# A change to a kernel

A Trainium2 kernel in Tile. Each change is traced through the code before it is run; then its result is given, and at the end why.

## The inputs

From the reference program:

~~~python
D_MODEL = 1024
BATCH = 1
SEQ = 1024
DEPTH = 1
CHUNK = 64
CONV_DIM = D_MODEL // 2
CONV_WIDTH = 31
N_HEADS = 8
HEAD_DIM = 64
ATT_DIM = N_HEADS * HEAD_DIM
QBLOCK = 128
D_FF = ((8 * D_MODEL + 3 * 256 - 1) // (3 * 256)) * 256
EPS = 1e-6
IN_COLS = 2 * CONV_DIM + 3 * ATT_DIM + 2 * D_MODEL
kernel_name = "hybrid_conformer_conv_stickbreaking_block"
_drawn_inputs = setup_inputs
def setup_inputs(seed: int = 0) -> dict:
    key = jax.random.key(seed)
    ks = jax.random.split(key, 20)
    f32 = jnp.float32
    def w(k, shape, fan_in):
        return jax.random.normal(k, shape, f32) * (fan_in ** -0.5)
    def gain(k, n):
        return 1.0 + 0.05 * jax.random.normal(k, (n,), f32)
    def bias(k, n):
        return 0.02 * jax.random.normal(k, (n,), f32)
    return {
        'x': jax.random.normal(ks[0], (BATCH, SEQ, D_MODEL), f32),
        'norm_mix_pre': gain(ks[1], D_MODEL),
        'w_in': w(ks[2], (D_MODEL, IN_COLS), D_MODEL),
        'conv_dw_w': w(ks[3], (CONV_WIDTH, CONV_DIM), CONV_WIDTH),
        'conv_dw_b': bias(ks[4], CONV_DIM),
        'conv_ln_g': gain(ks[5], CONV_DIM),
        'conv_ln_b': bias(ks[6], CONV_DIM),
        'w_conv_branch': w(ks[7], (CONV_DIM, D_MODEL), CONV_DIM),
        'b_conv_branch': bias(ks[8], D_MODEL),
        'w_att_branch': w(ks[9], (ATT_DIM, D_MODEL), ATT_DIM),
        'w_out': w(ks[10], (D_MODEL, D_MODEL), D_MODEL),
        'norm_mix_post': gain(ks[11], D_MODEL),
        'norm_ffn_pre': gain(ks[12], D_MODEL),
        'w_ffn_up': w(ks[13], (D_MODEL, 2 * D_FF), D_MODEL),
        'w_ffn_down': w(ks[14], (D_FF, D_MODEL), D_FF),
        'norm_ffn_post': gain(ks[15], D_MODEL),
    }
def setup_inputs(seed=0):
    import zlib
    import numpy as np
    out = dict(_drawn_inputs(seed))
    spreads = {}
    factors = {'conv_ln_b': 4.867, 'b_conv_branch': 3.19}
    for name, (base, spread) in spreads.items():
        noise = np.random.default_rng([zlib.crc32(name.encode()), seed]).standard_normal(out[name].shape)
        drawn = base * np.exp(spread * noise) if base else spread * noise
        out[name] = __import__('jax').numpy.asarray(drawn.astype(out[name].dtype))
    for name, factor in factors.items():
        out[name] = (out[name] * factor).astype(out[name].dtype)
    return out
~~~

## The kernel

This version passes the check below. Parts that the changes do not touch are left out, as marked.

~~~python
from contextlib import ExitStack
import concourse.bass as bass
import concourse.tile as tile
from concourse import mybir
from concourse._compat import with_exitstack
F32 = mybir.dt.float32
F32R = mybir.dt.float32r
BF16 = mybir.dt.bfloat16
AF = mybir.ActivationFunctionType
ALU = mybir.AluOpType
PSUM = bass.MemoryType.PSUM
DRAM = bass.MemoryType.DRAM
P = 128
S = 1024
D = 1024
NT = S // P
NK = D // P
HALF = 512
CONV_W = 31
NCB = 4
# ... lines 21 to 27 stand in the diff
QSCALE = 0.125
ROOT = 1.0 / 32.0
VG, VF, VLG, VLB, VDB, VBB = 0, 8, 16, 20, 24, 28
NVEC = 36
@with_exitstack
def layer_kernel(ctx, tc, x, vecs, dww, gains, ident_d, mask_d, wv, wi, wbr, wo, wu, wd, out):
    nc = tc.nc
    PE, V, A, G, SP = nc.tensor, nc.vector, nc.scalar, nc.gpsimd, nc.sync
    def pool(name, bufs=1, **kw):
        return tc.tile_pool(name=name, bufs=bufs, reuse_waits="tile", **kw)
    const = ctx.enter_context(pool("const"))
    smp = ctx.enter_context(pool("smp"))
    wst = ctx.enter_context(pool("wst"))
    big_ctx = ExitStack()
    big = big_ctx.enter_context(pool("big"))
    work_ctx = ExitStack()
    work = work_ctx.enter_context(pool("work"))
    drp = ctx.enter_context(tc.tile_pool(name="drp", bufs=1, space=DRAM))
    x1d = drp.tile([S, D], F32, name="x1d")
# ... lines 47 to 51 left out
    hH = big.tile([P, NK, S], F32R, name="hH")
    hL = big.tile([P, NK, S], F32R, name="hL")
    def load_w(src, pl=None, bufs=2, n=1024, sub=None):
        pl = pl or wst
        raw = wst.tile([P, 1024], F32, name="wraw", tag="wraw", bufs=2)[:, 0:n]
        SP.dma_start(out=raw, in_=src)
        wh = pl.tile([P, n], F32R, name="wh", tag="wh", bufs=bufs)
        wl = pl.tile([P, n], F32R, name="wl", tag="wl", bufs=bufs)
        A.activation(out=wh, in_=raw, func=AF.Copy)
        (sub or G).tensor_tensor(out=wl, in0=raw, in1=wh.bitcast(F32), op=ALU.subtract)
        return wh, wl
    def mm3(ps, steps, first=True, last=True):
        n = len(steps)
        for j, (lh, ll, rh, rl) in enumerate(steps):
            PE.matmul(ps, lhsT=lh, rhs=rh, start=(first and j == 0), stop=False)
            PE.matmul(ps, lhsT=lh, rhs=rl, start=False, stop=False)
        for j, (lh, ll, rh, rl) in enumerate(steps):
            PE.matmul(ps, lhsT=ll, rhs=rh, start=False, stop=(last and j == n - 1))
    def dense_T(w, c, ps, rhs=None, nk=NK):
        wh, wl = w
        cs = slice(c * HALF, (c + 1) * HALF)
        steps = []
# ... lines 74 to 78 left out
    def w4(nm):
        return work.tile([P, S + 32], F32, name=nm, tag="w4", bufs=3)
    def small(nm, n=1):
# ... lines 82 to 89 left out
        G.tensor_tensor(out=r, in0=v, in1=mhalf if n == 1 else mhalf.broadcast_to([P, n]), op=ALU.pow)
        return r
    def transpose_split(psp, tag, src, tb):
        for half in range(2):
            tp = psp.tile([P, 4, P], F32, name="tp", tag=tag)
# ... lines 95 to 108 left out
    def v_block(ws, tb):
        ps = psd.tile([P, HALF], F32, name="psv", tag="d")
        steps = []
        for k in range(NK):
            wh, wl = ws[k // 4]
# ... lines 114 to 121 left out
        src = ps[:, 0:256].rearrange("p (h d) -> p h d", d=64)
        A.activation(out=v[:, :, 0:64], in_=src, func=AF.Copy)
        V.tensor_tensor(out=v[:, :, 64:128], in0=src, in1=v[:, :, 0:64].bitcast(F32), op=ALU.subtract)
        return v
    vts = []
    with pool("prep") as pp:
# ... lines 128 to 133 left out
        def fetch(tb):
            xts[tb] = w4("xt")[:, 0:D]
            for cs in parts_of(tb):
                SP.dma_start(out=xts[tb][:, cs], in_=x[tb * P:(tb + 1) * P, cs])
            if tb == 0:
                SP.dma_start(out=ident, in_=ident_d)
                SP.dma_start(out=gpre, in_=gains[0:1, :].broadcast_to([P, D]))
        def pre(tb):
            if tb > 1:
                fetch(tb)
            xt = xts[tb]
            parts = parts_of(tb)
            junk = pp.tile([P, D], BF16, name="junk", tag="junk", bufs=1)
            sst = small("sst", 2)
# ... lines 148 to 156 left out
        wvt.append(load_w(wv[0, 0], pp, sub=V))
        pre(1)
        wvt.append(load_w(wv[0, 1], pp, sub=V))
        for tb in range(1, NT):
            if tb + 1 < NT:
                pre(tb + 1)
            transpose_split(psz, "z", xts[tb], tb)
            vts.append(v_block(wvt, tb - 1))
        vts.append(v_block(wvt, NT - 1))
    SP.dma_start(out=mask, in_=mask_d)
    SP.dma_start(out=vec, in_=vecs)
    SP.dma_start(out=dw, in_=dww)
    ap_ = att_ctx.enter_context(pool("attp"))
    att_raw = [arp.tile([P, S], F32, name=f"ar{p}", tag="ar", bufs=4) for p in range(4)]
    qfix = []
    for n in range(2):
        q = ap_.tile([P, HALF + 4], F32, name=f"qf{n}", tag=f"qf{n}")
        G.memset(q[:, HALF:HALF + 1], 1.0)
        qfix.append(q)
    qturn = [0]
    def k_tiles():
        return [ap_.tile([P, S], F32R, name="kst", tag="kq", bufs=6) for _ in range(2)]
    def k_chunk(w, ks, c):
        cs = slice(c * HALF, (c + 1) * HALF)
        ps = psd.tile([P, HALF], F32, name="psk", tag="d")
        dense_T(w, c, ps)
        for par in range(2):
            t = ks[par]
            r = slice(par * 64, par * 64 + 64)
            o = slice(64 - par * 64, 128 - par * 64)
            A.activation(out=t[r, cs], in_=ps[r, :], func=AF.Copy)
            V.tensor_tensor(out=t[o, cs], in0=ps[r, :], in1=t[r, cs].bitcast(F32), op=ALU.subtract)
    def q_tiles():
        return [ap_.tile([P, S], F32R, name="qh", tag="kq", bufs=6) for _ in range(2)], ap_.tile([P, S], F32R, name="ql", tag="ql", bufs=2)
    def q_chunk(w, qs, c):
        cs = slice(c * HALF, (c + 1) * HALF)
        ps = psd.tile([P, HALF], F32, name="psq", tag="d")
        dense_T(w, c, ps)
        qh, ql = qs
        for par in range(2):
            th = qh[par]
            r = slice(par * 64, par * 64 + 64)
# ... lines 199 to 205 stand in the diff
        r = slice(par * 64, par * 64 + 64)
        ts_ = slice(i * P, (i + 1) * P)
        nn = max(n, 256)
# ... lines 209 to 215 stand in the diff
        q = qfix[qturn[0] % len(qfix)]
        qturn[0] += 1
        R = ap_.tile([P, HALF + 8], F32, name="R", tag="R", bufs=RBUFS)
        A.activation(out=q[:, 0:n], in_=z[:, 0:n], func=AF.Sigmoid, scale=-1.0)
        A.activation(out=sg[:, 0:n], in_=z[:, 0:n], func=AF.Sigmoid)
        if diag:
            d = q[:, 0:n][:, ::-1]
            V.tensor_tensor_scan(out=R[:, 3:3 + n][:, ::-1], data0=d, data1=d, initial=1.0, op0=ALU.mult, op1=ALU.bypass)
            G.memset(R[:, 3 + n:4 + n], 0.0)
            V.tensor_tensor(out=R[:, 4:3 + n], in0=sg[:, 0:n - 1], in1=R[:, 4:3 + n], op=ALU.mult)
        else:
            d = q[:, 1:n + 1][:, ::-1]
            V.tensor_tensor_scan(out=R[:, 4:4 + n][:, ::-1], data0=d, data1=d, initial=carry, op0=ALU.mult, op1=ALU.bypass)
            G.tensor_tensor(out=R[:, 4:4 + n], in0=sg[:, 0:n], in1=R[:, 4:4 + n], op=ALU.mult)
        return R
    def rows_of(h, m, qk):
        rows = []
        for ii in range(2):
            i = 2 * m + ii
            n_all = (i + 1) * P
            if n_all > HALF:
                r1 = chunk(h % 2, qk, i, 1, n_all - HALF, True, None)
                r0 = chunk(h % 2, qk, i, 0, HALF, False, r1[:, 3:4])
                rows.append((r0, r1))
            else:
                rows.append((chunk(h % 2, qk, i, 0, n_all, True, None), None))
# ... lines 242 to 246 left out
    def av_step(h, m, b, aH, aL, vt):
# ... lines 248 to 251 left out
        for jj in range(2):
            j = 2 * b + jj
            PE.matmul(av, lhsT=vt[j][:, hh, :], rhs=aH[:, jj, :], start=(j == 0), stop=False)
            PE.matmul(av, lhsT=vt[j][:, hh, :], rhs=aL[:, jj, :], start=False, stop=(j == 2 * m + 1))
        if m % 2 == 1 and b == m:
            cs = slice((m // 2) * HALF, (m // 2 + 1) * HALF)
            o = slice((h % 2) * 64, (h % 2) * 64 + 64)
            tmp = ap_.tile([64, HALF], F32, name="avt", tag="avt", bufs=1)
            A.activation(out=tmp, in_=avs[0][64:128, :], func=AF.Copy)
            dst = att_raw[h // 2][o, cs].rearrange("p (u i q) -> p u i q", i=2, q=P)
            for ii in range(2):
                V.tensor_tensor(out=dst[:, :, ii, :], in0=halves(avs[0][0:64, :])[:, :, 1 - ii, :], in1=halves(tmp)[:, :, 1 - ii, :], op=ALU.add)
# ... lines 264 to 266 left out
    def weigh(h, m, rows, vt, mid=None):
        for b in range(m + 1):
            tp = pst.tile([P, 2, 2, P], F32, name="tpa", tag="tp")
            n = 3 if b == m else 4
            for jj in range(2):
                j = 2 * b + jj
                for ii in range(2):
                    if jj == 0 or ii == 1 or b < m:
                        src = rows[ii][j // 4]
                        o = 4 + (j % 4) * P
                        PE.transpose(out=tp[:, jj, 1 - ii, :], in_=src[:, o:o + P], identity=ident)
            aH = ap_.tile([P, 2, 256], F32R, name="aH", tag="aH", bufs=ABUFS)
            aL = ap_.tile([P, 2, 256], F32R, name="aL", tag="aL", bufs=ABUFS)
            flat = [t.rearrange("p a b -> p (a b)") for t in (aH, aL)]
            tpf = tp.rearrange("p a b c -> p (a b c)")[:, 0:n * P]
            A.activation(out=flat[0][:, 0:n * P], in_=tpf, func=AF.Copy)
            V.tensor_tensor(out=flat[1][:, 0:n * P], in0=tpf, in1=flat[0][:, 0:n * P].bitcast(F32), op=ALU.subtract)
            if n == 3:
                for t in flat:
                    G.memset(t[:, n * P:4 * P].bitcast(F32), 0.0)
            pend.append((h, m, b, aH, aL, vt))
            drain(1)
            if mid and b == 1:
                mid()
    fills = {}
    def at(idx, fn, *args):
        fills.setdefault(idx, []).append((fn, args))
    wts, pairs = {}, {}
    def load_pair(pr, what):
        wts[what] = load_w(wi[(12 if what == "k" else 8) + pr])
        if what == "k":
# ... lines 298 to 304 stand in the diff
        wts[f"v{kk}"] = load_w(wv[1, kk])
    def v2_block(tb):
        vts2.append(v_block([wts["v0"], wts["v1"]], tb))
    us = []
    def load_glu(cb, what):
        wts[what] = load_w(wi[{"g": 4, "a": 0, "t": 28}[what] + cb])
        if what == "g":
            u = w4("u")
            G.memset(u[:, 0:CONV_W - 1], 0.0)
            us.append(u)
    def glu_chunk(cb, what, c, bank):
        ps = bank("psg")
        dense_T(wts[what], c, ps)
        dst = us[cb][:, CONV_W - 1 + c * HALF:CONV_W - 1 + (c + 1) * HALF]
        if what == "g":
            A.activation(out=dst, in_=ps, func=AF.Sigmoid)
        else:
            V.tensor_tensor(out=dst, in0=ps, in1=dst, op=ALU.mult)
    def bank_d(nm):
        return psd.tile([P, HALF], F32, name=nm, tag="d")
# ... lines 325 to 331 left out
    for pr, (l0, l1, c0, c1, c2, c3) in ((1, (2, 3, 4, 6, 8, 9)), (2, (10, 11, 12, 13, 14, 15)), (3, (19, 20, 21, 23, 24, 25))):
        at(l0, load_pair, pr, "k")
        at(l1, load_pair, pr, "q")
        at(c0, pair_chunk, pr, "k", 0)
        at(c1, pair_chunk, pr, "q", 0)
        at(c2, pair_chunk, pr, "k", 1)
        at(c3, pair_chunk, pr, "q", 1)
# ... lines 339 to 341 left out
    for tb in range(NT):
# ... lines 343 to 357 left out
    for idx in range(4 * NH + 1):
# ... lines 359 to 364 left out
        if prev:
            mid = (lambda: glu_chunk(1, "a", 1, bank_d)) if cur is None else None
# ... lines 367 to 371 left out
    def bank(nm):
        return ps8.tile([P, HALF], F32, name=nm, tag="d")
    with pool("mix") as mp:
# ... lines 375 to 384 left out
        def dw_ops(cb):
# ... lines 386 to 388 left out
            def first():
# ... lines 390 to 397 left out
            ops = [(first, ())]
# ... lines 399 to 412 left out
        def att_split(pr):
            th = mp.tile([P, S], F32R, name="attH", tag="hl", bufs=8)
# ... lines 415 to 435 left out
        order = [("t", 0), ("t", 1), ("g", 2), ("a", 2), ("t", 2), ("g", 3), ("a", 3), ("t", 3), ("t", 4), ("t", 5), ("t", 6), ("t", 7)] + [("c", d) for d in range(NK)]
# ... lines 437 to 450 left out
        for pr in range(4):
# ... lines 452 to 455 left out
        for kind, j in order:
# ... lines 457 to 461 left out
            if kind == "t":
                w2 = next_branch()
                mg = mp.tile([P, S], F32, name="mg", tag="mg", bufs=8)
                for c in range(2):
                    cs = slice(c * HALF, (c + 1) * HALF)
# ... lines 467 to 496 left out
        for c in range(2):
            cs = slice(c * HALF, (c + 1) * HALF)
# ... lines 499 to 502 left out
        for cb in range(NCB):
            for c in range(2):
                cs = slice(c * HALF, (c + 1) * HALF)
# ... lines 506 to 511 left out
        V.tensor_tensor(out=sqs[3], in0=sqs[2], in1=sqs[3], op=ALU.add)
        V.tensor_tensor(out=sqs[3], in0=sqs[1], in1=sqs[3], op=ALU.add)
# ... lines 514 to 516 left out
        for tb in range(NT):
# ... lines 518 to 522 left out
        for cb in range(NCB):
            for c in range(2):
                cs = slice(c * HALF, (c + 1) * HALF)
# ... lines 526 to 530 left out
            V.tensor_tensor(out=sy, in0=accs[cb], in1=sy, op=ALU.mult)
            th = mp.tile([P, S], F32R, name="yH", tag="hl", bufs=8)
            tl = mp.tile([P, S], F32R, name="yL", tag="hl", bufs=8)
            A.activation(out=th, in_=sy, func=AF.Copy)
            V.tensor_tensor(out=tl, in0=sy, in1=th.bitcast(F32), op=ALU.subtract)
            yHL.append((th, tl))
        def conv_out(d):
            w2 = next_branch()
            for c in range(2):
                cs = slice(c * HALF, (c + 1) * HALF)
                pb = bank("pb")
                dense_T(w2, c, pb, yHL, 4)
                sgt = gates[d][c]
                V.scalar_tensor_tensor(out=sgt, in0=pb, scalar=vec[:, VBB + d:VBB + d + 1], in1=sgt, op0=ALU.add, op1=ALU.mult)
                V.tensor_tensor(out=merged[d][:, cs], in0=merged[d][:, cs], in1=sgt, op=ALU.add)
        def merge_split(d):
            for c in range(2):
                cs = slice(c * HALF, (c + 1) * HALF)
                A.activation(out=hH[:, d, cs], in_=merged[d][:, cs], func=AF.Copy)
                V.tensor_tensor(out=hL[:, d, cs], in0=merged[d][:, cs], in1=hH[:, d, cs].bitcast(F32), op=ALU.subtract)
# ... lines 551 to 554 left out
            gate_half(d, 1)
        for d in range(NK):
            conv_out(d)
            if d + ahead < NK:
                gate_half(d + ahead, 0)
                gate_half(d + ahead, 1)
                if d + ahead == NK - 1:
                    for k in range(2):
                        wos.append(load_w(wo[k]))
                    for dd in range(d + 1):
                        merge_split(dd)
            else:
                merge_split(d)
    mix_ctx.close()
    tctx = ExitStack()
# ... lines 570 to 578 stand in the diff
        tsl, es = slice(tb * P, (tb + 1) * P), slice(e * HALF, (e + 1) * HALF)
        for d in ds:
            PE.matmul(pb, lhsT=hH[:, d, tsl], rhs=wos[d][0][:, es], start=(d == 0), stop=False)
            PE.matmul(pb, lhsT=hL[:, d, tsl], rhs=wos[d][0][:, es], start=False, stop=False)
            PE.matmul(pb, lhsT=hH[:, d, tsl], rhs=wos[d][1][:, es], start=False, stop=(d == NK - 1))
# ... lines 584 to 589 stand in the diff
        pos_[tb] = [bank("po"), bank("po")]
    for d in range(NK):
        for tb in range(2):
            for e in range(2):
                out_steps(tb, e, [d], pos_[tb][e])
    normed = {}
    def post(tb):
        tsl = slice(tb * P, (tb + 1) * P)
        xt = op_.tile([P, D], F32, name="xr", tag="xr", bufs=3)
        SP.dma_start(out=xt, in_=x[tsl, :])
        sst = small("sst", 2)
        x1 = w4("x1")[:, 0:D]
        for e in range(2):
            es = slice(e * HALF, (e + 1) * HALF)
            A.activation(out=x1[:, es], in_=pos_[tb][e], func=AF.Square, scale=ROOT, accum_out=sst[:, e:e + 1])
        r = power_of(sst[:, 0:1], 1, sst[:, 1:2])
        for e in range(2):
            es = slice(e * HALF, (e + 1) * HALF)
            V.scalar_tensor_tensor(out=x1[:, es], in0=pos_[tb][e], scalar=r, in1=gpost[:, es], op0=ALU.mult, op1=ALU.mult)
        V.tensor_tensor(out=x1, in0=x1, in1=xt, op=ALU.add)
        SP.dma_start(out=x1d[tsl, :], in_=x1)
        ssq = small("ssq")
        A.activation(out=xt, in_=x1, func=AF.Square, scale=ROOT, accum_out=ssq)
        r2 = power_of(ssq)
        V.scalar_tensor_tensor(out=xt, in0=x1, scalar=r2, in1=gffn, op0=ALU.mult, op1=ALU.mult)
        normed[tb] = xt
    FIRST, LATER = slice(0, HALF), slice(HALF, S)
    B11 = (hH[:, 0:4, FIRST], hL[:, 0:4, FIRST])
    B21 = (hH[:, 4:8, FIRST], hL[:, 4:8, FIRST])
# ... lines 619 to 624 stand in the diff
            k = half * 4 + kk
            ins = PE.transpose(out=tp[:, kk, :], in_=normed[tb][:, k * P:(k + 1) * P], identity=ident)
            if pin[0]:
                tc.keep_in_program_order(ins)
        return tp
    pin = [False]
    def operands(tb):
        ps = slice((tb % 4) * P, (tb % 4) * P + P)
        def at_(t):
            return [o[:, :, ps] for o in t]
        def as_f32(t):
            return t.bitcast(F32)
        if tb < 4:
            for half, t in ((0, B11), (1, B21)):
                tp = flip(tb, half)
                h, l = at_(t)
# ... lines 641 to 678 stand in the diff
        wl = pl.tile([P, n], F32R, name="wl", tag=f"{tag}l", bufs=bufs)
        A.activation(out=wh, in_=src, func=AF.Copy)
        (low or G).tensor_tensor(out=wl, in0=src, in1=wh.bitcast(F32), op=ALU.subtract)
        return wh, wl
    def prep_a(f):
        raws[f] = [wst.tile([P, 1024], F32, name="rg", tag="wraw", bufs=2)]
        SP.dma_start(out=raws[f][0], in_=wu[f])
        w = split(raws[f][0], wst)
# ... lines 687 to 709 stand in the diff
        raws[f].append(fp.tile([P, 1024], F32, name="ru", tag="ru", bufs=2))
        SP.dma_start(out=raws[f][1], in_=wu[f + NFB])
    def prep_b(f):
        rg, ru = raws[f]
        s12 = fp.tile([P, 1024], F32, name="s12", tag="s", bufs=2)
        s1, s2 = s12[:, 0:HALF], s12[:, HALF:1024]
        V.tensor_tensor(out=s1, in0=ru[:, 0:HALF], in1=ru[:, HALF:1024], op=ALU.add)
        V.tensor_tensor(out=s2, in0=s1, in1=rg[:, 0:HALF], op=ALU.subtract)
        w = split(s12, fp)
        ops[f][5], ops[f][6] = (w, 0), (w, HALF)
        s34 = fp.tile([P, 1024], F32, name="s34", tag="s", bufs=2)
        V.tensor_tensor(out=s34[:, 0:HALF], in0=rg[:, 0:HALF], in1=ru[:, 0:HALF], op=ALU.subtract)
        V.tensor_tensor(out=s34[:, HALF:1024], in0=rg[:, HALF:1024], in1=s2, op=ALU.subtract)
        w = split(s34, fp)
        ops[f][7], ops[f][3] = (w, 0), (w, HALF)
    def prep_c(f):
        ops[f][4] = (split(raws[f][1][:, HALF:1024], fp, HALF, tag="c", bufs=1), 0)
    OPERAND = {1: B11, 2: B21, 3: B22, 4: T4, 5: T1, 6: T2, 7: T3}
# ... lines 728 to 742 stand in the diff
            early[f] = [bank("m1")]
            product(f, 1, early[f][0])
        if len(early[f]) == 1:
            early[f].append(bank("m2"))
            product(f, 2, early[f][1])
# ... lines 748 to 754 stand in the diff
        product(f, 6, p6)
        V.tensor_tensor(out=u2, in0=p6, in1=u2, op=ALU.add)
        mid(0)
        p5 = bank("m5")
        product(f, 5, p5)
        mid(1)
        p7 = bank("m7")
# ... lines 762 to 787 stand in the diff
        else:
            (a11, a21), (a12, a22) = quads[0], quads[1]
            keep(2, a12)
            keep(4, a22)
            s = {i: half_tile(f"sa{i}", "a", 8) for i in (5, 6, 7, 3)}
            G.tensor_tensor(out=s[5], in0=a21, in1=a22, op=ALU.add)
            G.tensor_tensor(out=s[7], in0=a11, in1=a21, op=ALU.subtract)
            G.tensor_tensor(out=s[6], in0=s[5], in1=a11, op=ALU.subtract)
            G.tensor_tensor(out=s[3], in0=a12, in1=s[6], op=ALU.subtract)
# ... lines 797 to 884 stand in the diff
                V.tensor_tensor(out=u2[p], in0=ps, in1=u2[p], op=ALU.add)
            elif i == 7:
                V.tensor_tensor(out=u3[p], in0=ps, in1=u2[p], op=ALU.add)
                G.tensor_tensor(out=u2[p], in0=u2[p], in1=c22[p], op=ALU.add)
                G.tensor_tensor(out=c22[p], in0=u3[p], in1=c22[p], op=ALU.add)
# ... lines 890 to 937 stand in the diff
            if n + AHEAD + 2 < N:
# ... lines 939 to 954 stand in the diff
    from concourse.bass_utils import run_bass_kernel_spmd
    g = {k: np.asarray(v) for k, v in inputs.items()}
    def blocks(w, n):
        kk = w.shape[0] // P
        return np.ascontiguousarray(w.reshape(kk, P, n, P).transpose(2, 1, 0, 3)).reshape(n, P, kk * P)
    def cols(v):
        return v.reshape(-1, P).T
    w_in = g["w_in"]
    vecs = np.concatenate([cols(g[n]) for n in ("norm_mix_pre", "norm_ffn_pre", "conv_ln_g", "conv_ln_b", "conv_dw_b", "b_conv_branch")], axis=1)
    dww = g["conv_dw_w"].T.reshape(NCB, P, CONV_W).transpose(1, 0, 2)
    gains = np.stack([g[n] for n in ("norm_mix_pre", "norm_mix_post", "norm_ffn_pre", "norm_ffn_post")])
    wv = w_in[:, 2048:2560].reshape(2, 4, P, 2, 256).transpose(3, 0, 2, 1, 4).reshape(2, 2, P, 1024)
    idx = np.arange(P)
    mask = np.where(idx[None, :] >= idx[:, None], MASKED, 0.0)
    arrays = {
        "x": g["x"].reshape(S, D),
# ... lines 971 to 978 left out
        "wo": g["w_out"].reshape(NK, P, D),
        "wu": blocks(g["w_ffn_up"], 2 * NFB),
        "wd": g["w_ffn_down"].reshape(NFB // 2, 2, P, 2, HALF).transpose(1, 3, 2, 0, 4).reshape(4, P, NFB // 2 * HALF),
# ... lines 982 to 984 left out
    for name, a in arrays.items():
        a = np.ascontiguousarray(a)
        in_map[f"in_{name}"] = a
        args.append(nc.dram_tensor(f"in_{name}", a.shape, mybir.dt.from_np(a.dtype), kind="ExternalInput").ap())
    args.append(nc.dram_tensor("out_0", (S, D), F32, kind="ExternalOutput").ap())
# ... lines 990 to 992 left out
    return r.results[0]["out_0"].reshape(1, S, D)
~~~

## The check

Each version is built for the chip and then run in the instruction-level simulator with its race detector on. The run must end, and the outputs must be finite and agree with the reference within bounds. A version can fail by a data race, a semaphore race, a deadlock, NaN or inf, wrong values, a read of memory that it has not written, or a refusal by the build. The simulator fills memory that was never written with NaN and refuses most reads of bytes that still belong to an earlier tile. Tile gives a tile its slot at its first write; tiles of one tag take their slots in the order in which the code first writes them, while other ready work may be reordered; a deadlock over slots is found when the kernel is built.

## Change 1, to the kernel above

~~~diff
--- before.py
+++ after.py
@@ -21,7 +21,7 @@
 NH = 8
 NFB = 22
 RBUFS = 6
-ABUFS = 4
+ABUFS = 3
 SGT = 8
 EPS = 1e-6
 MASKED = -1e30
@@ -199,7 +199,7 @@
             o = slice(64 - par * 64, 128 - par * 64)
             A.activation(out=th[r, cs], in_=ps[r, :], func=AF.Copy, scale=QSCALE)
             SP.dma_start(out=th[o, cs].bitcast(F32), in_=th[r, cs].bitcast(F32))
-            V.scalar_tensor_tensor(out=ql[r, cs], in0=ps[r, :], scalar=QSCALE, in1=th[r, cs].bitcast(F32), op0=ALU.mult, op1=ALU.subtract)
+            V.scalar_tensor_tensor(out=ql[par][r, cs], in0=ps[r, :], scalar=QSCALE, in1=th[r, cs].bitcast(F32), op0=ALU.mult, op1=ALU.subtract)
     def chunk(par, qk, i, c, n, diag, carry):
         ks, (qhs, ql) = qk
         kst, qh = ks[par], qhs[par]
@@ -209,7 +209,7 @@
         z = psz.tile([P, HALF], F32, name="z", tag="z")
         cs = slice(c * HALF, c * HALF + nn)
         PE.matmul(z[:, 0:nn], lhsT=qh[:, ts_], rhs=kst[:, cs], start=True, stop=False)
-        PE.matmul(z[:, 0:nn], lhsT=ql[r, ts_], rhs=kst[r, cs], start=False, stop=True)
+        PE.matmul(z[:, 0:nn], lhsT=ql[par][:, ts_], rhs=kst[:, cs], start=False, stop=True)
         if diag:
             V.tensor_tensor(out=z[:, n - P:n], in0=z[:, n - P:n], in1=mask, op=ALU.add)
         sg = ap_.tile([P, HALF], F32, name="sg", tag="sg", bufs=3)
@@ -298,7 +298,10 @@
             pairs[pr] = ([ap_.tile([P, S], F32R, name="kst", tag=f"k{j}", bufs=1 + j) for j in range(2)], None)
         else:
             qh = [ap_.tile([P, S], F32R, name="qh", tag=f"q{j}", bufs=1 + j) for j in range(2)]
-            pairs[pr] = (pairs[pr][0], (qh, ap_.tile([P, S], F32R, name="ql", tag="ql", bufs=2)))
+            ql = [ap_.tile([P, S], F32R, name="ql", tag=f"ql{j}", bufs=1 + j) for j in range(2)]
+            for j in range(2):
+                G.memset(ql[j][64 - j * 64:128 - j * 64, :].bitcast(F32), 0.0)
+            pairs[pr] = (pairs[pr][0], (qh, ql))
     def pair_chunk(pr, what, c):
         (k_chunk if what == "k" else q_chunk)(wts[what], pairs[pr][what == "q"], c)
     def load_v2(kk):
@@ -570,9 +573,7 @@
     t2 = tctx.enter_context(pool("t2p", side="right")).tile([P, 2, 4, HALF], F32R, name="t2")
     op_ctx = ExitStack()
     op_ = op_ctx.enter_context(pool("outp"))
-    gpost = op_.tile([P, D], F32, name="gpost")
-    gffn = op_.tile([P, D], F32, name="gffn")
-    leadw = [op_.tile([P, HALF], F32R, name=n) for n in ("leadh", "leadl")]
+    t3 = tctx.enter_context(pool("t3p", side="right")).tile([P, 2, 4, HALF], F32R, name="t3")
     def load_o(k):
         wos.append(load_w(wo[k], op_, bufs=6))
     def out_steps(tb, e, ds, pb):
@@ -584,6 +585,8 @@
     pos_ = {}
     for k in range(2, NK):
         load_o(k)
+    gpost = op_.tile([P, D], F32, name="gpost")
+    gffn = op_.tile([P, D], F32, name="gffn")
     SP.dma_start(out=gpost, in_=gains[1:2, :].broadcast_to([P, D]))
     SP.dma_start(out=gffn, in_=gains[2:3, :].broadcast_to([P, D]))
     for tb in range(2):
@@ -619,6 +622,7 @@
     T1 = (hH[:, 0:4, LATER], hL[:, 0:4, LATER])
     B22 = (hH[:, 4:8, LATER], hL[:, 4:8, LATER])
     T2 = (t2[:, 0], t2[:, 1])
+    T3 = (t3[:, 0], t3[:, 1])
     def flip(tb, half):
         tp = bank("tp").rearrange("p (k q) -> p k q", q=P)
         for kk in range(4):
@@ -641,38 +645,38 @@
                 A.activation(out=h, in_=tp, func=AF.Copy)
                 V.tensor_tensor(out=l, in0=tp, in1=as_f32(h), op=ALU.subtract)
             return
-        b11, b22, t1, t2 = map(at_, (B11, B22, T1, T2))
-        sums = [op_.tile([P, 4, P], F32, name=n, tag="sum", bufs=4) for n in ("sum1", "sum2")]
+        b11, b22, t1, t2, t3 = map(at_, (B11, B22, T1, T2, T3))
+        s12 = w4("sums")[:, 0:D].rearrange("p (s k q) -> p s k q", k=4, q=P)
+        s1, s2 = s12[:, 0], s12[:, 1]
+        s3 = op_.tile([P, 4, P], F32, name="sum3", tag="sum3", bufs=1)
         tp = flip(tb, 0)
-        V.tensor_tensor(out=sums[0], in0=tp, in1=as_f32(b11[0]), op=ALU.subtract)
-        G.tensor_tensor(out=sums[0], in0=sums[0], in1=as_f32(b11[1]), op=ALU.subtract)
+        V.tensor_tensor(out=s1, in0=tp, in1=as_f32(b11[0]), op=ALU.subtract)
+        A.activation(out=s3, in_=tp, func=AF.Copy)
+        V.tensor_tensor(out=s1, in0=s1, in1=as_f32(b11[1]), op=ALU.subtract)
         tp = flip(tb, 1)
         A.activation(out=b22[0], in_=tp, func=AF.Copy)
-        V.tensor_tensor(out=sums[1], in0=tp, in1=sums[0], op=ALU.subtract)
+        V.tensor_tensor(out=s2, in0=tp, in1=s1, op=ALU.subtract)
         V.tensor_tensor(out=b22[1], in0=tp, in1=as_f32(b22[0]), op=ALU.subtract)
-        for (h, l), src, eng in ((t2, sums[1], V), (t1, sums[0], G)):
+        V.tensor_tensor(out=s3, in0=tp, in1=s3, op=ALU.subtract)
+        for (h, l), src, eng in ((t2, s2, V), (t1, s1, G), (t3, s3, G)):
             A.activation(out=h, in_=src, func=AF.Copy)
             eng.tensor_tensor(out=l, in0=src, in1=as_f32(h), op=ALU.subtract)
     def prod(ps, w, c0, t, first=True, last=True):
         mm3(ps, [(w[0][:, c0 + k * P:c0 + (k + 1) * P], w[1][:, c0 + k * P:c0 + (k + 1) * P], t[0][:, k, :], t[1][:, k, :]) for k in range(4)], first, last)
     for tb in range(2):
         post(tb)
-    leadraw = None
     for tb in range(2, NT):
         pos_[tb] = [bank("po"), bank("po")]
-        for e in range(2):
-            out_steps(tb, e, range(NK), pos_[tb][e])
+        if tb < NT - 1:
+            for e in range(2):
+                out_steps(tb, e, range(NK), pos_[tb][e])
+        else:
+            for d in range(NK):
+                for e in range(2):
+                    out_steps(tb, e, [d], pos_[tb][e])
         operands(tb - 2)
         post(tb)
-        if tb == 4:
-            leadraw = w4("leadr")[:, 0:HALF]
-            SP.dma_start(out=leadraw, in_=wu[0, :, 0:HALF])
-            A.activation(out=leadw[0], in_=leadraw, func=AF.Copy)
-            G.tensor_tensor(out=leadw[1], in0=leadraw, in1=leadw[0].bitcast(F32), op=ALU.subtract)
     early = {}
-    early[0] = [bank("m1")]
-    prod(early[0][0], leadw, 0, B11)
-    operands(NT - 2)
     raws, ops = {}, {}
     def split(src, pl, n=1024, low=None, tag="w", bufs=2):
         wh = pl.tile([P, n], F32R, name="wh", tag=f"{tag}h", bufs=bufs)
@@ -687,23 +691,47 @@
         ops[f] = {1: (w, 0), 2: (w, HALF)}
     prep_a(0)
     prep_a(1)
-    early[0].append(bank("m2"))
+    early[0] = [bank("m1"), bank("m2")]
+    prod(early[0][0], *ops[0][1], B11)
+    operands(NT - 2)
     prod(early[0][1], *ops[0][2], B21)
-    early[1] = [bank("m1"), bank("m2")]
-    prod(early[1][0], *ops[1][1], B11)
-    prod(early[1][1], *ops[1][2], B21)
+    prep_a(2)
+    for f in (1, 2):
+        early[f] = [bank("m1"), bank("m2")]
+        prod(early[f][0], *ops[f][1], B11)
+        prod(early[f][1], *ops[f][2], B21)
     pin[0] = True
     operands(NT - 1)
     op_ctx.close()
     work_ctx.close()
-    t34 = tctx.enter_context(pool("t34p", side="right")).tile([P, 2, 2, 4, HALF], F32R, name="t34")
-    T3, T4 = [(t34[:, n, 0], t34[:, n, 1]) for n in range(2)]
+    NG = NFB // 2
+    t4 = tctx.enter_context(pool("t4p", side="right")).tile([P, 2, 4, HALF], F32R, name="t4")
+    T4 = (t4[:, 0], t4[:, 1])
     up_ctx = ExitStack()
     fp = up_ctx.enter_context(pool("upp"))
-    NG = NFB // 2
+    for tag, w, n in (("ru", 1024, 2), ("s", 1024, 2)):
+        fp.tile([P, w], F32, name=f"{tag}0", tag=tag, bufs=n)
+    sums = [drp.tile([P, S], F32, name=f"wsum{i}_{j}") for i in (4, 5, 6, 7) for j in range((NG + 1) // 2)]
+    late = []
+    def flush():
+        for to, src in late:
+            SP.dma_start(out=to, in_=src)
+        late.clear()
+    def weight_sums(f):
+        g, o = f // 2, (f % 2) * 256
+        q = fp.tile([P, 4, 256], F32, name="q", tag="q", bufs=1)
+        for r in range(4):
+            SP.dma_start(out=q[:, r, :], in_=wd[r, :, g * HALF + o:g * HALF + o + 256])
+        V.tensor_tensor(out=q[:, 0, :], in0=q[:, 1, :], in1=q[:, 0, :], op=ALU.subtract)
+        V.tensor_tensor(out=q[:, 1, :], in0=q[:, 3, :], in1=q[:, 1, :], op=ALU.subtract)
+        V.tensor_tensor(out=q[:, 3, :], in0=q[:, 3, :], in1=q[:, 0, :], op=ALU.subtract)
+        V.tensor_tensor(out=q[:, 2, :], in0=q[:, 3, :], in1=q[:, 2, :], op=ALU.subtract)
+        to = slice((g % 2) * HALF + o, (g % 2) * HALF + o + 256)
+        for i, r in ((5, 0), (7, 1), (6, 3), (4, 2)):
+            late.append((sums[(i - 4) * ((NG + 1) // 2) + g // 2][:, to], q[:, r, :]))
     acts = [[drp.tile([P, S], F32, name=f"act{i}_{j}") for j in range((NG + 1) // 2)] for i in range(7)]
     def ev(nm):
-        return fp.tile([P, HALF], F32, name=nm, tag="ev", bufs=4)
+        return fp.tile([P, HALF], F32, name=nm, tag="ev", bufs=3)
     def half_tile(nm, tag, bufs):
         return fp.tile([P, HALF], F32, name=nm, tag=tag, bufs=bufs)
     def fetch_up(f):
@@ -728,15 +756,15 @@
     def product(f, i, ps, first=True, last=True):
         w, c0 = ops[f][i]
         prod(ps, w, c0, OPERAND[i], first, last)
-    def difference(to, t):
+    def make_t4():
         for k in range(4):
             tmp = fp.tile([P, 1024], F32, name="tmp", tag="s", bufs=2)
             da, db = tmp[:, 0:HALF], tmp[:, HALF:1024]
-            V.tensor_tensor(out=da, in0=T2[0][:, k, :].bitcast(F32), in1=t[0][:, k, :].bitcast(F32), op=ALU.subtract)
-            G.tensor_tensor(out=db, in0=T2[1][:, k, :].bitcast(F32), in1=t[1][:, k, :].bitcast(F32), op=ALU.subtract)
+            V.tensor_tensor(out=da, in0=T2[0][:, k, :].bitcast(F32), in1=B21[0][:, k, :].bitcast(F32), op=ALU.subtract)
+            G.tensor_tensor(out=db, in0=T2[1][:, k, :].bitcast(F32), in1=B21[1][:, k, :].bitcast(F32), op=ALU.subtract)
             V.tensor_tensor(out=da, in0=da, in1=db, op=ALU.add)
-            A.activation(out=to[0][:, k, :], in_=da, func=AF.Copy)
-            G.tensor_tensor(out=to[1][:, k, :], in0=da, in1=to[0][:, k, :].bitcast(F32), op=ALU.subtract)
+            A.activation(out=T4[0][:, k, :], in_=da, func=AF.Copy)
+            V.tensor_tensor(out=T4[1][:, k, :], in0=da, in1=T4[0][:, k, :].bitcast(F32), op=ALU.subtract)
     quads = {}
     def up(f, mid):
         if f not in early:
@@ -748,7 +776,7 @@
         p1, p2 = early[f]
         u2 = ev("u2")
         A.activation(out=u2, in_=p1, func=AF.Copy)
-        gate1 = half_tile("c11", "c", 4)
+        gate1 = half_tile("c11", "c", 3)
         V.tensor_tensor(out=gate1, in0=p2, in1=u2, op=ALU.add)
         A.activation(out=gate1, in_=gate1, func=AF.Silu)
         p6 = bank("m6")
@@ -762,26 +790,26 @@
         product(f, 7, p7)
         u3 = ev("u3")
         V.tensor_tensor(out=u3, in0=p7, in1=u2, op=ALU.add)
-        up2 = half_tile("c22", "c", 4)
+        up2 = half_tile("c22", "c", 3)
         V.tensor_tensor(out=up2, in0=p5, in1=u3, op=ALU.add)
         V.tensor_tensor(out=u2, in0=p5, in1=u2, op=ALU.add)
+        p3 = bank("m3")
+        product(f, 3, p3)
+        gate2 = half_tile("c12", "c", 3)
+        V.tensor_tensor(out=gate2, in0=p3, in1=u2, op=ALU.add)
+        A.activation(out=gate2, in_=gate2, func=AF.Silu)
+        a2 = half_tile("a2", "a", 8)
+        V.tensor_tensor(out=a2, in0=up2, in1=gate2, op=ALU.mult)
+        mid(2)
         p4 = bank("m4")
         product(f, 4, p4)
         a1 = half_tile("a1", "a", 8)
         V.tensor_tensor(out=a1, in0=u3, in1=p4, op=ALU.subtract)
         V.tensor_tensor(out=a1, in0=a1, in1=gate1, op=ALU.mult)
-        p3 = bank("m3")
-        product(f, 3, p3)
-        mid(2)
-        gate2 = half_tile("c12", "c", 4)
-        V.tensor_tensor(out=gate2, in0=p3, in1=u2, op=ALU.add)
-        A.activation(out=gate2, in_=gate2, func=AF.Silu)
-        a2 = half_tile("a2", "a", 8)
-        V.tensor_tensor(out=a2, in0=up2, in1=gate2, op=ALU.mult)
         g = f // 2
         gs = slice((g % 2) * HALF, (g % 2) * HALF + HALF)
         def keep(i, t):
-            SP.dma_start(out=acts[i - 1][g // 2][:, gs], in_=t)
+            late.append((acts[i - 1][g // 2][:, gs], t))
         quads[f % 2] = (a1, a2)
         if f % 2 == 0:
             keep(1, a1)
@@ -797,88 +825,107 @@
             for i in (5, 7, 6, 3):
                 keep(i, s[i])
     fetch_up(0)
+    prep_b(0)
+    prep_c(0)
+    make_t4()
     fetch_up(1)
-    prep_b(0)
-    difference(T3, B11)
-    prep_c(0)
-    difference(T4, B21)
     for f in range(NFB):
         def mid(n, f=f):
-            if f + 1 >= NFB:
-                return
             if n == 0:
-                if f + 1 > 1:
+                flush()
+                if 2 < f + 1 < NFB:
                     prep_a(f + 1)
+                if 1 < f + 1 < NFB:
                     fetch_up(f + 1)
             elif n == 1:
-                pass
-            else:
+                weight_sums(f)
+            elif f + 1 < NFB:
                 prep_b(f + 1)
                 prep_c(f + 1)
         up(f, mid)
     up_ctx.close()
     tctx.close()
     big_ctx.close()
-    resl = ctx.enter_context(pool("resl"))
-    resr = ctx.enter_context(pool("resr", side="right"))
-    left = [resl.tile([P, HALF], F32, name=f"resl{n}") for n in range(32)]
-    right = [resr.tile([P, HALF], F32, name=f"resr{n}") for n in range(24)]
-    units = left[0::2] + right[16:24] + right[0:8] + left[1:8:2] + left[17:24:2] + right[8:16]
-    Q = {q: units[n * NG:(n + 1) * NG] for n, q in enumerate(("11", "21", "12", "22"))}
-    QROW = {"11": 0, "12": 1, "21": 2, "22": 3}
+    tctx, big_ctx = ExitStack(), ExitStack()
+    NSETS = 6
+    sr = tctx.enter_context(pool("setr", side="right"))
     with pool("downp") as dp:
+        sets = [wst, sr] + [dp] * (NSETS - 2)
+        def of_set(n, nm, dt, tag):
+            pl = sets[n % NSETS]
+            if pl is dp:
+                tag = f"{tag}{n % NSETS}"
+            return pl.tile([P, 1024], dt, name=nm, tag=tag, bufs=2)
+        steps = [list(range(g, min(g + 2, NG))) for g in range(0, NG, 2)]
+        BASE = {1: 0, 2: 2, 3: 3}
+        order = [1, 2, 5, 6, 7, 4, 3]
+        work_list = [(i, gs) for i in order for gs in steps]
+        made = {}
+        def fetch(n):
+            i, gs = work_list[n]
+            w = len(gs) * HALF
+            ra, rb = [of_set(n, nm, F32, "wraw")[:, 0:w] for nm in ("ra", "rb")]
+            if i in BASE:
+                SP.dma_start(out=rb, in_=wd[BASE[i], :, gs[0] * HALF:gs[0] * HALF + w])
+            else:
+                SP.dma_start(out=rb, in_=sums[(i - 4) * len(steps) + gs[0] // 2][:, 0:w])
+            SP.dma_start(out=ra, in_=acts[i - 1][gs[0] // 2][:, 0:w])
+            made[n] = (ra, rb)
+        def ready(n):
+            both = []
+            for src, eng in zip(made[n], (G, V)):
+                w = src.shape[1]
+                h, l = of_set(n, "wh", F32R, "wh")[:, 0:w], of_set(n, "wl", F32R, "wl")[:, 0:w]
+                A.activation(out=h, in_=src, func=AF.Copy)
+                eng.tensor_tensor(out=l, in0=src, in1=h.bitcast(F32), op=ALU.subtract)
+                both.append((h, l))
+            made[n] = both
+        def cell(n, p, ps):
+            i, gs = work_list[n]
+            (ah, al), (bh, bl) = made[n]
+            todo = []
+            for j, g in enumerate(gs):
+                o = j * HALF
+                cs, ns = slice(o + p * P, o + (p + 1) * P), slice(o, o + HALF)
+                todo.append((ah[:, cs], al[:, cs], bh[:, ns], bl[:, ns]))
+            mm3(ps, todo, first=gs[0] == 0, last=gs[-1] == NG - 1)
+        N = len(work_list)
+        AHEAD = 3
+        for n in range(AHEAD + 2):
+            fetch(n)
+            if n == 1:
+                flush()
+        for n in range(AHEAD):
+            ready(n)
         gpo = dp.tile([P, D], F32, name="gpo")
         SP.dma_start(out=gpo, in_=gains[3:4, :].broadcast_to([P, D]))
         def four(nm):
             return [dp.tile([P, HALF], F32, name=f"{nm}{p}") for p in range(4)]
-        u2, c11 = four("du2"), four("dc11")
-        u3, c22 = left[9:16:2], left[25:32:2]
+        u2, u3, c11, c22 = four("du2"), four("du3"), four("dc11"), four("dc22")
         c12, c21 = u2, u3
-        steps = [list(range(g, min(g + 2, NG))) for g in range(0, NG, 2)]
-        pend_q = {}
-        def load_q(q, gs):
-            for g in gs:
-                SP.dma_start(out=Q[q][g], in_=wd[QROW[q], :, g * HALF:(g + 1) * HALF])
-        SOURCE = {1: "11", 2: "21", 5: "11", 6: "11", 7: "12", 4: "11", 3: "22"}
-        NEEDS = {1: "11", 2: "21", 5: "12", 6: "22"}
-        def weights(i, gs, pl):
-            for g in gs:
-                t = Q[SOURCE[i]][g]
-                if i == 5:
-                    V.tensor_tensor(out=t, in0=Q["12"][g], in1=t, op=ALU.subtract)
-                elif i == 6:
-                    V.tensor_tensor(out=t, in0=Q["22"][g], in1=t, op=ALU.subtract)
-                elif i == 7:
-                    V.tensor_tensor(out=t, in0=Q["22"][g], in1=t, op=ALU.subtract)
-                elif i == 4:
-                    V.tensor_tensor(out=t, in0=t, in1=Q["21"][g], op=ALU.subtract)
-            wh = pl.tile([P, 1024], F32R, name="wh", tag="wh", bufs=2)
-            wl = pl.tile([P, 1024], F32R, name="wl", tag="wl", bufs=2)
-            for n, g in enumerate(gs):
-                ns = slice(n * HALF, (n + 1) * HALF)
-                A.activation(out=wh[:, ns], in_=Q[SOURCE[i]][g], func=AF.Copy)
-                V.tensor_tensor(out=wl[:, ns], in0=Q[SOURCE[i]][g], in1=wh[:, ns].bitcast(F32), op=ALU.subtract)
-            return wh, wl
-        def squares(row, half, src, sst):
+        sst1 = [dp.tile([P, 2], F32, name=f"ss1{p}") for p in range(4)]
+        def square(half, src, sst):
             junk = dp.tile([P, HALF], BF16, name="junk", tag="junk", bufs=1)
             A.activation(out=junk, in_=src, func=AF.Square, scale=ROOT, accum_out=sst[:, half:half + 1])
-        def finish(tb, parts, sst, eng):
-            tsl = slice(tb * P, (tb + 1) * P)
+        def gained(e, t, eng):
+            eng.tensor_tensor(out=t, in0=t, in1=gpo[:, e * HALF:(e + 1) * HALF], op=ALU.mult)
+        def x1_of(tb):
             xt = dp.tile([P, D], F32, name="x1r", tag="x1r", bufs=2)
-            SP.dma_start(out=xt, in_=x1d[tsl, :])
+            SP.dma_start(out=xt, in_=x1d[tb * P:(tb + 1) * P, :])
+            return xt
+        def finish(tb, parts, sst, xt):
             r = power_of(sst[:, 0:1], 1, sst[:, 1:2])
             for e in range(2):
                 es = slice(e * HALF, (e + 1) * HALF)
-                V.scalar_tensor_tensor(out=parts[e], in0=parts[e], scalar=r, in1=gpo[:, es], op0=ALU.mult, op1=ALU.mult)
-                eng.tensor_tensor(out=parts[e], in0=parts[e], in1=xt[:, es], op=ALU.add)
-                SP.dma_start(out=out[tsl, es], in_=parts[e])
-        sst1 = [dp.tile([P, 2], F32, name=f"ss1{p}") for p in range(4)]
+                V.scalar_tensor_tensor(out=parts[e], in0=parts[e], scalar=r, in1=xt[:, es], op0=ALU.mult, op1=ALU.add)
+                SP.dma_start(out=out[tb * P:(tb + 1) * P, es], in_=parts[e])
         def evacuate(i, p, ps):
             if i == 1:
                 A.activation(out=u2[p], in_=ps, func=AF.Copy)
             elif i == 2:
                 V.tensor_tensor(out=c11[p], in0=ps, in1=u2[p], op=ALU.add)
-                squares(p, 0, c11[p], sst1[p])
+                square(0, c11[p], sst1[p])
+                gained(0, c11[p], G)
             elif i == 5:
                 A.activation(out=c22[p], in_=ps, func=AF.Copy)
             elif i == 6:
@@ -890,48 +937,18 @@
             elif i == 4:
                 V.tensor_tensor(out=c21[p], in0=u3[p], in1=ps, op=ALU.subtract)
                 sst = small("ss2", 2)
-                squares(p + 4, 0, c21[p], sst)
-                squares(p + 4, 1, c22[p], sst)
-                finish(p + 4, (c21[p], c22[p]), sst, G)
+                square(0, c21[p], sst)
+                square(1, c22[p], sst)
+                gained(0, c21[p], V)
+                gained(1, c22[p], G)
+                finish(p + 4, (c21[p], c22[p]), sst, x1_of(p + 4))
             else:
+                xt = x1_of(p)
                 V.tensor_tensor(out=c12[p], in0=ps, in1=u2[p], op=ALU.add)
-                squares(p, 1, c12[p], sst1[p])
-                finish(p, (c11[p], c12[p]), sst1[p], G if p < 2 else V)
-        order = [1, 2, 5, 6, 7, 4, 3]
-        work_list = [(i, gs) for i in order for gs in steps]
-        made = {}
-        def fetch(n):
-            i, gs = work_list[n]
-            if i in NEEDS:
-                load_q(NEEDS[i], gs)
-            a = (wst, dp)[n % 2].tile([P, 1024], F32, name="ra", tag="wraw", bufs=2)[:, 0:len(gs) * HALF]
-            SP.dma_start(out=a, in_=acts[i - 1][gs[0] // 2][:, 0:len(gs) * HALF])
-            made[n] = a
-        def ready(n):
-            i, gs = work_list[n]
-            pl = (wst, dp)[n % 2]
-            wh = pl.tile([P, 1024], F32R, name="wh", tag="wh", bufs=2)[:, 0:len(gs) * HALF]
-            wl = pl.tile([P, 1024], F32R, name="wl", tag="wl", bufs=2)[:, 0:len(gs) * HALF]
-            A.activation(out=wh, in_=made[n], func=AF.Copy)
-            G.tensor_tensor(out=wl, in0=made[n], in1=wh.bitcast(F32), op=ALU.subtract)
-            made[n] = ((wh, wl), weights(i, gs, pl))
-        def cell(n, p, ps):
-            i, gs = work_list[n]
-            (ah, al), (bh, bl) = made[n]
-            todo = []
-            for j, g in enumerate(gs):
-                o = j * HALF
-                cs, ns = slice(o + p * P, o + (p + 1) * P), slice(o, o + HALF)
-                todo.append((ah[:, cs], al[:, cs], bh[:, ns], bl[:, ns]))
-            mm3(ps, todo, first=gs[0] == 0, last=gs[-1] == NG - 1)
-        N = len(work_list)
-        AHEAD = 1
-        for n in range(AHEAD + 2):
-            fetch(n)
-        for n in range(AHEAD):
-            ready(n)
-        LATE = 2
-        banks = {}
+                square(1, c12[p], sst1[p])
+                gained(1, c12[p], V)
+                finish(p, (c11[p], c12[p]), sst1[p], xt)
+        banks = []
         for n, (i, gs) in enumerate(work_list):
             if gs[0] == 0:
                 banks = [bank("md") for _ in range(4)]
@@ -939,16 +956,18 @@
                 fetch(n + AHEAD + 2)
             if n + AHEAD < N:
                 ready(n + AHEAD)
-            if n >= N - LATE:
+            if i == order[-1]:
                 continue
             for p in range(4):
                 cell(n, p, banks[p])
                 if gs[-1] == NG - 1:
                     evacuate(i, p, banks[p])
         for p in range(4):
-            for n in range(N - LATE, N):
+            for n in range(N - len(steps), N):
                 cell(n, p, banks[p])
-            evacuate(3, p, banks[p])
+            evacuate(order[-1], p, banks[p])
+    tctx.close()
+    big_ctx.close()
 def kernel(**inputs):
     import numpy as np
     import concourse.bacc as bacc
~~~

### Trace

**Step 1. Inventory, in diff order.**
- `ABUFS` 4 to 3: tags `aH`, `aL`.
- `ql` becomes a list indexed by `par`; the second score matmul contracts all 128 rows.
- `load_pair` makes tags `ql0` (1 slot) and `ql1` (2 slots), with G memsets.
- `t3` enters on the right during the output phase; `leadw` goes; `gpost`, `gffn` move.
- `operands` takes its sums from tag `w4` and `sum3`, and fills `T3`.
- The last output block interleaves its two banks.
- `prep_a(2)` and `early[2]` are added before `pin[0] = True` and `operands(NT - 1)`.
- Up phase: `t4`, DRAM `sums`, tag `q`, deferred stores in `late`, `ev` and `c` with 3 slots, new order of m3 and m4.
- Down phase: resident weights go; six sets; `AHEAD = 3`; the gain is applied before the final scale.

**Step 2. Is the full-height `ql` matmul right?** In `k_chunk`, rows `r` of `kst` hold the high part and rows `o` the low part. `ql[par]` rows `r` hold the low part of q. For j=0 the memset covers rows 64:128, and for j=1 rows 0:64, exactly the other half. The added product is zero times a finite low part, and the first matmul already reads the same `kst` bytes. Values agree.

**Step 3. Can the early memset block on `ql0`?** Pair 2 loads q at index 11, which is also the last block of head 2. The loop's order inside an index is left out. If the memset comes first in code, it waits for reads that need nothing from it, and that work can be scheduled ahead. No cycle is visible. `q_tiles` still returns a single `ql`; its callers, if any, are not printed.

**Step 4. Space for attention and `ABUFS`.** `ql` gains 4096 bytes, while `aH` and `aL` each lose 2048. The sum is unchanged. After `pend.append`, `drain(1)` runs; its body is left out, and nothing printed shows more than three tiles alive.

**Step 5. Output-phase space.** Printed buffers: `wst` 24576, `big` 65536, `w4` 3*4224=12672, `op_` weights 49152, gains 8192, `xr` 12288, `sum3` 2048, `t2` and `t3` 32768: 207232 bytes. The up phase before the change holds 24576+65536+16384+32768+69632 = 208896 with the same const and smp, and it fitted. The new up phase adds 4096 for `q` and removes 2048 from `ev` and 2048 from `c`, so it is the same. No excess shows, apart from any unseen `work` tags.

**Step 6. Operand algebra.** `s1` is tp0-B11, `s2` is tp1-s1, and `s3` is tp1-tp0, the old T2-B11. The ScalarE copy into `s3` reads PSUM legally, and the in-place V op has one PSUM input. Values close.

**Step 7. How many `wraw` tiles are alive around `prep_a(2)`?** Each `prep_a` executes
`raws[f] = [wst.tile([P, 1024], F32, name="rg", tag="wraw", bufs=2)]`.
First call: rg(0) takes one slot. Second: rg(1) takes the other. Third: rg(2) needs rg(0) released. But rg(0) is still to be read by `prep_b(0)`: `in1=rg[:, 0:HALF]` for s2, then both halves again for s34. Those reads stand after the pools are changed. Therefore the DMA into rg(2) waits for `prep_b(0)`. In the old order, rg(2) was fetched in f=1, after `prep_b(0)`. The `wh` and `wl` slots do not matter here, since operand pair 0 is finished by the two `early[0]` products.

**Step 8. What waits for rg(2)?** `split` makes its weights from rg(2), and the `for f in (1, 2)` loop multiplies them into `early[2]`, banks `m1` and `m2` of tag `d`. After that, `operands(NT - 1)` calls `flip`, which takes `bank("tp")`, also tag `d`. First writes within a tag follow code order, so tp of block 7 cannot be written before `early[2]`'s banks. In addition `pin[0] = True` passes those transposes to `tc.keep_in_program_order(ins)`. So block 7's transposes wait for rg(2).

**Step 9. Can `prep_b(0)` nevertheless run first?** It needs `ru` and `s` slots of `fp`. `fp` opens after `op_ctx.close()` and `work_ctx.close()`, with `big` still below it, so its base is the base of `work`. In order, the tags are `ru` at 0 to 8192 and `s` at 8192 to 16384. The old `w4` slots are 0 to 4224, 4224 to 8448 and 8448 to 12672. `operands(7)` writes `s12 = w4("sums")` only after its transposes.
- In slot 0 it overlaps both `ru` slots, since the second begins at 4096.
- In slot 1 or 2 it overlaps the first `s` slot, 8192 to 12288.

`prep_b(0)` reads `ru` and uses both `s` slots, s12 and s34, before rg(0) is released. Thus every choice depends on the end of the `sums` tile of block 7.
Could the base be elsewhere? `fp` needs 69632 bytes, and the room between `big` and `t4` is nearly all of that, so it must lie over `work` and `op_`. The two dummy `fp.tile` calls fix tag order but free no bytes.

**Step 10. The circle.** rg(2) DMA waits for release of rg(0); that waits for V in `prep_b(0)`; that waits for the old `sums` bytes; those wait for block 7's transposes; those wait for the `early[2]` banks; those wait for rg(2). Reordering ready work cannot open it, because no member is ready.

**Step 11. Up-phase deferrals.** Odd f holds two old `a` tiles, two new and four sums: eight. `flush()` in the next `mid(0)` issues their stores before the next `a1`. `q` has one slot, and its stores are also issued before the next `weight_sums`. The results are B12-B11, B22-B12, B22-(B12-B11), and that minus B21. The old code's product 4 weights match.

**Step 12. Down phase.** `sums` index (i-4)*6+g//2 matches on both sides; the last step has width 512. The final `flush` follows `up_ctx.close()` but precedes the first `dp` write, as fetches 0 and 1 use `wst` and `sr`. Whether the builder permits a read of a closed pool's tile is not shown. `gained` multiplies by the gain after `square`, so the norm is unchanged, and `finish` scales and adds x1.

**Step 13. Weighing.** The arithmetic closes where printed. The third `rg` in a two-slot tag, placed ahead of the only readers that free the first, gives a circle through the `w4` bytes and the bank order. It is independent of timing, and slot deadlocks are found in the build, before any value or race. The remaining doubt is the exact placement of `fp`; the closed-pool read ranks second. The forecast is a deadlock.

Verdict before the run: it deadlocks (chance of passing: 12 in 100).

### Result

The version deadlocked.

~~~text
DeadlockException: Deadlock detected!
Tile rg_6572 (needed by I-6573, InstDMACopy from kernel.py::689) is waiting for a slot of tag 'wraw' of pool 'wst' (bufs=2); all of that tag's slots are held by rg_6509, rg_6515.
If the tiles on a line above must be live at the same time, raise bufs= for their tag or give some of them another tag.
  line 1009, in kernel: with tile.TileContext(nc) as tc:
~~~

## Trying a fix

Steps 7 to 10 found it: rg_6572 is the third `rg`; rg_6509 and rg_6515 are those of f=0 and f=1, holding both `wraw` slots. A repair can give `early[2]` its weights without a third live `rg`, fetching the lasting copy after `prep_b(0)`.

~~~diff
--- before.py
+++ after.py
@@ -696,5 +696,8 @@
     operands(NT - 2)
     prod(early[0][1], *ops[0][2], B21)
-    prep_a(2)
+    lead = w4("rg2")[:, 0:D]
+    SP.dma_start(out=lead, in_=wu[2])
+    lead_w = split(lead, wst)
+    ops[2] = {1: (lead_w, 0), 2: (lead_w, HALF)}
     for f in (1, 2):
         early[f] = [bank("m1"), bank("m2")]
@@ -834,4 +837,7 @@
             if n == 0:
                 flush()
+                if f == 1:
+                    raws[2] = [wst.tile([P, 1024], F32, name="rg", tag="wraw", bufs=2)]
+                    SP.dma_start(out=raws[2][0], in_=wu[2])
                 if 2 < f + 1 < NFB:
                     prep_a(f + 1)
~~~

The early split of block 2 reads a `w4` tile that dies before `work` is reused, so block 7 waits for nothing in `fp`. The second fetch at f=1 follows `prep_b(0)`, which frees rg(0), and precedes `fetch_up(2)`. No bytes are added. With eight banks, six early ones leave two for the `tp` tiles. The remaining risks are left-out lines, the bank count, and the final `flush()` reading tiles of the closed `fp`; a pass is more likely than not. Chance of passing: 70 in 100.

The patched version passed the check.

The run confirms that no third live `rg` is needed for `early[2]`; the patched version was not run on a chip. The patch cures the fault and keeps both early products of block 2. Its cost is a second load of `wu[2]`. Dropping `early[2]` and loading block 2 at f=1 would be another place to mend. The forecast's eight banks guess at a left-out line; the pass does not show the number.

## Why change 1 failed

The deciding rule is that tiles of one tag are first written in code order and that a slot returns only after its tile's last use, here the last read of rg(0) in `prep_b(0)`. Its first half comes from the check's description; the message shows the third `rg` waiting and names the two that hold the slots. Before the change, the guard `if f + 1 > 1:` put `prep_a(2)` at f=1, after `prep_b(0)` had read the first `rg`, and no product of block 2 stood ahead of `operands(NT - 1)`.

On a chip. The build stops while the instructions are being ordered, so no program exists and nothing reaches a chip.

On a chip. The build stops while the instructions are being ordered, so no program exists and nothing reaches a chip.

The trace in hindsight. Step 7 decided it, and steps 8 to 10 closed the circle. Step 9 rested partly on an inference about where `fp` and the `w4` slots lie; the message confirms only the `wraw` wait and its holders. Steps 4 and 5 leaned on left-out lines. The second suspicion, in step 12, was the final `flush()` after `up_ctx.close()`. The patched version keeps that order and passes, so the build permits those reads. It also keeps the `ql` and `T3` algebra, the three-slot `aH` and `aL`, and the single-slot `q`, so those doubts close for the check.

To carry over. When a prefetch is moved ahead of a pool change, count its live tiles against the tag's `bufs` and find the last reader of the oldest one. If that reader writes into the pool opened later, or needs tiles written there, check whether the old pool's remaining work is queued behind the prefetch or behind work that needs it, for instance through another tag.
